# A change to a kernel

A Trainium2 kernel in raw Bass. Each change is traced through the code before it is run; then its result is given, and at the end why.

## The inputs

From the reference program:

~~~python
D_MODEL = 1024
BATCH = 1
SEQ = 256
DEPTH = 2
GRID_W = 64
CTX_LEN = 256
HEAD_DIM = 64
BLK = 128
WINDOW = 128
ROPE_THETA = 10000.0
EPS = 1e-6
NEG = -1e30
N_HEADS_A = 8
N_KV_A = 2
GROUP_A = N_HEADS_A // N_KV_A
N_HEADS_B = 8
N_KV_B = 2
GROUP_B = N_HEADS_B // N_KV_B
QA_W = N_HEADS_A * HEAD_DIM
KVA_W = N_KV_A * HEAD_DIM
QB_W = N_HEADS_B * HEAD_DIM
KVB_W = N_KV_B * HEAD_DIM
IN_AB = QA_W + 2 * KVA_W + QB_W + 2 * KVB_W
AB_SPLITS = (QA_W, QA_W + KVA_W, QA_W + 2 * KVA_W, QA_W + 2 * KVA_W + QB_W, QA_W + 2 * KVA_W + QB_W + KVB_W)
MIX_AB = QA_W + QB_W
N_HEADS_C = 8
DV_C = 2 * HEAD_DIM
IN_C = 3 * N_HEADS_C * DV_C
MIX_C = N_HEADS_C * DV_C
N_GROUPS = 4
EXPERTS_PER_GROUP = 8
N_EXPERTS = N_GROUPS * EXPERTS_PER_GROUP
TOP_K = 2
D_EXPERT = 512
N_EVEN = (DEPTH + 1) // 2
N_ODD = DEPTH // 2
NSA_HEADS = 8
NSA_KV_GROUPS = 2
NSA_HEAD_DIM = 64
NSA_BRANCHES = 3
CMP_BLOCK = 32
CMP_STRIDE = 16
CMP_HIDDEN = 256
SEL_BLOCK = 64
N_SELECT = 16
N_LOCAL = 2
MLA_HEADS = 8
def setup_inputs(seed=0):
    out = dict(first_inputs(seed))
    for name, value in second_inputs(seed + 1).items():
        if name != "x":
            out[name + "_2"] = value
    return out
def setup_inputs(seed=0):
    import zlib
    import numpy as np
    out = dict(_drawn_inputs(seed))
    spreads = {}
    factors = {'norm_mix': 3.235,
     'qn_a': 8.0,
     'kn_a': 8.0,
     'sink_a': 8.0,
     'qn_b': 8.0,
     'kn_b': 8.0,
     'qn_c': 6.568,
     'kn_c': 6.87,
     'lam_c': 2.722,
     'b_group': 5.61,
     'b_expert': 8.0,
     'cmp_pos_k_2': 7.8,
     'mla_q_norm_2': 8.0,
     'mla_kv_norm_2': 3.194,
     'nsa_out_norm_2': 4.353,
     'mla_out_norm_2': 4.192,
     'mlp_norm_2': 2.843}
    for name, (base, spread) in spreads.items():
        noise = np.random.default_rng([zlib.crc32(name.encode()), seed]).standard_normal(out[name].shape)
        drawn = base * np.exp(spread * noise) if base else spread * noise
        out[name] = __import__('jax').numpy.asarray(drawn.astype(out[name].dtype))
    for name, factor in factors.items():
        out[name] = (out[name] * factor).astype(out[name].dtype)
    return out
~~~

## The kernel

This version passes the check below. Parts that the changes do not touch are left out, as marked.

~~~python
from contextlib import ExitStack, contextmanager
import numpy as np
import concourse.bass as bass
from concourse import mybir
P = 128
D = 1024
KB = D // P
DEPTH = 2
SEQ = 256
CTX = 256
TOK = SEQ + CTX
HD = 64
# ... lines 13 to 27 left out
RING = 6
# ... lines 29 to 43 left out
    at, out = 0, {}
# ... lines 45 to 48 left out
def constants():
# ... lines 50 to 57 left out
    rows, cols = np.repeat(np.arange(4, dtype=np.float32), 64), np.tile(np.arange(64, dtype=np.float32), 4)
# ... lines 59 to 81 left out
        self.places, self.at, self.count, self.user = EARLY_PLACES, 0, 0, {}
    def resize(self, size):
        self.places, self.at = list(range(size)), 0
    def take(self):
        slot = self.places[self.at % len(self.places)]
        before = self.user.get(slot)
# ... lines 88 to 91 left out
class Tally:
    def __init__(self, sem, unit=1):
        self.sem, self.unit, self.n, self.laps = sem, unit, 0, []
    def value(self, back=0):
        value = (self.n - back) * self.unit
        if not self.laps:
            return max(value, 0)
        for i, per in self.laps:
            if per:
                value = value + i * (per * self.unit)
        return value
    def next(self, more=1):
        self.n += more
        return self.value()
@contextmanager
def laps(eng, trips, per):
    with eng.Fori(0, trips) as i:
# ... lines 109 to 112 left out
        for t, m in per.items():
            assert t.n - start[t] == m, (t.sem, t.n - start[t], m)
# ... lines 115 to 117 left out
def build(nc, t):
# ... lines 119 to 123 left out
    with ctx:
        def sb(name, shape, dt=f32):
            return ctx.enter_context(nc.sbuf_tensor(name, shape, dt))
        def sem(name):
            return ctx.enter_context(nc.semaphore(name))
        par, con = sb("par", [P, par_w]), sb("con", [P, con_w])
        ring = sb("ring", [P, RING, CHUNK])
        X = sb("X", [P, 4, D])
        hT = sb("hT", [P, KB, TOK])
        gate = sb("gate", [P, 2, 2, D])
        rows = sb("rows", [P, 4, D])
        arena = sb("arena", [P, 18432])
        psum = ctx.enter_context(nc.psum_tensor("psum", [P, 8, 512], f32))
        def pa(name, at=0, width=None):
            o, w = par_at[name]
            return par[:, o + at:o + at + (width or w - at)]
        def co(name, at=0, width=None):
# ... lines 141 to 143 left out
        cpad = sb("cpad", [P, KB, 32])
        modT = [sb(f"modT{l}", [P, 48, 2]) for l in range(DEPTH)]
        mod_sum = sb("mod_sum", [P, 8]).rearrange("p (k r) -> p k r", r=2)
        x_rows = nc.dram_tensor("x_rows", (EXPERTS * SLOTS + P, D), f32).ap()
        slot_base, spill, x_place = sb("slot_base", [P, EXPERTS]), sb("spill", [P, 1]), sb("x_place", [P, 8])
        x_index = sb("x_index", [P, 8], i32)
        scale1 = sb("scale1", [P, 2, KB, 2])
        gain = sb("gain", [P, 2, KB, 2])
        gain8 = sb("gain8", [P, 6, HD])
        nsink = sb("nsink", [P, 8])
        lam = sb("lam", [P, 8])
# ... lines 155 to 161 stand in the diff
        blank = arena[:, 17408:18432]
        qT = arena[:, 0:4096].rearrange("p (h n) -> p h n", h=8)
        kD = arena[:, 4096:6144].rearrange("p (g n) -> p g n", g=4)
        vA = arena[:, 8192:9216].rearrange("p (t n) -> p t n", t=4)
        probs = arena[:, 12288:14336].rearrange("p (b n) -> p b n", b=2)
# ... lines 167 to 169 left out
        inv_unit = sb("inv_unit", [P, 2, 4, 2])
        inv_rows = arena[:, 16384:16896]
        oA = rows
# ... lines 173 to 175 left out
        R = [rows[:, 0, 0:512], rows[:, 0, 512:1024]]
        SQ, TX, TA, TB = rows[:, 1, 0:512], rows[:, 1, 512:1024], rows[:, 2, 0:512], rows[:, 2, 512:1024]
        KDUP = [rows[:, 3, 0:256], rows[:, 3, 256:512]]
        TMP = rows[:, 3, 512:1024]
# ... lines 180 to 191 left out
        mark = sb("mark", [P, 2])
# ... lines 193 to 206 left out
        spare = gate[:, :, :, :].rearrange("p a b n -> p (a b n)")
        kM = spare[:, 0:2048].rearrange("p (h n) -> p h n", h=8)
        VM = spare[:, 2048:3072].rearrange("p (t n) -> p t n", t=2)
        kC = spare[:, 3072:3104].rearrange("p (g n) -> p g n", g=2)
        q_rows = [arena[:, 13312 + 768 * m:14080 + 768 * m] for m in range(2)]
        k_rows = [arena[:, 14848 + 768 * m:15616 + 768 * m] for m in range(2)]
        LATENT, QUERY, KEYS, WINDOW = (1280, IN2 - 1280), (0, 512), (512, 512), (1024, 256)
        hv = spare[:, 3136:3392].rearrange("p (j h n) -> p j h n", j=2, h=8)
# ... lines 215 to 220 stand in the diff
        def slot_at(i):
            if i < RING:
                return ring[:, i, :]
            if i < 8:
                return rows[:, 2 * (i - RING):2 * (i - RING) + 2, :].rearrange("p a n -> p (a n)")
            if i < 10:
                return gate[:, i - 8, :, :].rearrange("p a n -> p (a n)")
            return arena[:, 12288 + CHUNK * (i - 10):12288 + CHUNK * (i - 9)]
        gate_diag = [arena[:, o:o + 2048].rearrange("p (w k n) -> p w k n", w=2, k=KB) for o in (10240, 16384)]
        params_in, consts_in, x_in, out_done = (sem(n) for n in ("params_in", "consts_in", "x_in", "out_done"))
        zeroed = sem("zeroed")
        loaded = [sem(f"loaded{i}") for i in range(max(EARLY_PLACES) + 1)]
        used = sem("used")
        mm_v, v_free = sem("mm_v"), sem("v_free")
        mm_a, a_free = sem("mm_a"), sem("a_free")
        v_step, a_step, p_step = sem("v_step"), sem("a_step"), sem("p_step")
        c_ready, mod_row = sem("c_ready"), sem("mod_row")
        x_tile = sem("x_tile")
        x_ready, ss_ready, rs_done, xn_ready, gain_ready = (sem(n) for n in ("x_ready", "ss_ready", "rs_done", "xn_ready", "gain_ready"))
        hs_ready, hs_done, rows_ready = sem("hs_ready"), sem("hs_done"), sem("rows_ready")
        att_s, att_m, att_e, att_t, att_tv, att_ta, att_pv, att_o = (
            sem(n) for n in ("att_s", "att_m", "att_e", "att_t", "att_tv", "att_ta", "att_pv", "att_o"))
        ab_scored, ab_biased, ab_exp, ab_inverse, ab_spread, ab_copied, ab_turned, ab_tv, ab_ta, ab_pv, ab_out = (
            sem("ab_" + n) for n in ("scored", "biased", "exp", "inverse", "spread", "copied", "turned", "tv", "ta", "pv", "out"))
        c_scored, c_biased, c_exp, c_mixed, c_turned, c_ta, c_pv, c_out = (
            sem("c_" + n) for n in ("scored", "biased", "exp", "mixed", "turned", "ta", "pv", "out"))
        routed, exp_ready, chosen, pick_ready, sil_ready = (
            sem(n) for n in ("routed", "exp_ready", "chosen", "pick_ready", "sil_ready"))
        final_in, c_in = sem("final_in"), sem("c_in")
        cleared, blanked, x_zeroed, x_placed, x_scattered, x_turned = (sem(n) for n in ("cleared", "blanked", "x_zeroed", "x_placed", "x_scattered", "x_turned"))
# ... lines 251 to 256 stand in the diff
        def row(src, off, n):
            return src[off:off + n]
        def cols512(w, c):
            return [w[512 * h:512 * h + 512, 512 * c:512 * c + 512].rearrange("(k p) n -> p k n", p=P) for h in range(2)]
        def rows_of(w, k, at, n):
# ... lines 262 to 264 left out
        def rows256(w, c):
            return w[256 * c:256 * c + 256, :].rearrange("(k p) n -> p k n", p=P)
        def steps_ab():
            out = []
            for tile in (2, 3, 0, 1):
                nk = 512 if tile >= 2 else 256
                wide = 512 // nk
                for kind in range(2):
                    for j in range(4 // wide):
                        out.append(dict(tile=tile, nk=nk, wide=wide, kind=kind, pair=j * wide, kv=2 * kind + j * wide // 2,
# ... lines 275 to 313 left out
        AB = [dict(norm=[(0, 8, 0)], v=None, q=(0, 4, 0), k=None),
# ... lines 315 to 327 left out
        def _(pool):
# ... lines 329 to 332 left out
            ss, hs, step = Tally(ss_ready), Tally(hs_ready), Tally(p_step)
            step.n = 1
            def rsqrt(out, total, n):
                pool.tensor_scalar(out, total, EPS * n, None, ALU.add).then_inc(p_step, 1)
                pool.wait_ge(p_step, step.next())
                return pool.tensor_tensor(out, out, mhalf[:, 0:out.shape[-1]], ALU.pow)
            def rsqrt_rows(nt):
                pool.wait_ge(ss_ready, ss.next())
                rsqrt(rstd[:, 0, 0:nt], sumsq[:, 0, 0:nt], D).then_inc(rs_done, 1)
            def rsqrt_heads(jobs, n, width=8):
                for j in range(jobs):
                    pool.wait_ge(hs_ready, hs.next())
                    b = 1 + (hs.n - 1) % 2
                    rsqrt(rstd[:, b, 0:width], sumsq[:, b, 0:width], n).then_inc(hs_done, 1)
# ... lines 347 to 350 left out
            def mixes(l):
                for m in range(2):
                    pool.wait_ge(mix_ready, 2 * l + m + 1)
                    rsqrt(rstd[:, 1 + m, 0:2], sumsq[:, 1 + m, 0:2], 512).then_inc(mix_done, 1)
# ... lines 355 to 391 left out
        def _(act):
            c_w = par_at["c"][1]
            act.dma_start(par[:, 0:c_w], t["params"][:, 0:c_w]).then_inc(c_in, 16)
            act.dma_start(par[:, c_w:], t["params"][:, c_w:]).then_inc(params_in, 16)
            jobs, chunks = Tally(mm_a), Tally(used)
# ... lines 397 to 400 left out
            def so_far(sem):
                return own.setdefault(sem.name, Tally(sem)).next()
            def next_bank():
                job[0] += 1
                return psum[:, 4 + (job[0] - 1) % 4, :]
# ... lines 406 to 422 left out
            def gates(l):
                for w in range(2):
                    for r in range(2 - l):
                        for h in range(2):
                            act.wait_ge(mm_a, jobs.next())
                            bank = next_bank()
                            act.activation(gate[:, w, r, 512 * h:512 * h + 512], bank, ACT.Copy).then_inc(a_free, 1)
                            act.wait_ge(a_free, so_far(a_free))
            def norm(n, which, tiles):
                act.wait_ge(gain_ready, n + 1)
                for r in (1, 0)[2 - len(tiles) // 2:]:
                    cols = slice(SEQ * (len(tiles) // 2 - 1 - r), SEQ * (len(tiles) // 2 - r))
                    for k in (2, 6):
                        act.wait_ge(mm_a, jobs.next())
# ... lines 437 to 442 left out
            def norm2(g):
                for m in range(2):
                    act.wait_ge(mm_a, jobs.next())
# ... lines 446 to 457 left out
            def project2(l):
                act.wait_ge(zeroed, 2)
                def latent_T(m):
                    act.wait_ge(mm_a, jobs.next())
# ... lines 462 to 466 left out
                def query_T(m):
                    act.wait_ge(mm_a, jobs.next())
                    act.activation(qT2[:, :, P * m:P * m + P], next_bank().rearrange("p (h n) -> p h n", h=4), ACT.Copy).then_inc(a_free, 1)
                def up_T(dst, m):
                    for j in range(2):
                        act.wait_ge(mm_a, jobs.next())
                        bank = next_bank()
                        act.activation(dst[0:MLA_D, 4 * j:4 * j + 4, P * m:P * m + P],
                                       bank[0:MLA_D, :].rearrange("p (h n) -> p h n", h=4), ACT.Copy).then_inc(a_free, 1)
                def keys_T(which, m):
                    act.wait_ge(mm_a, jobs.next())
                    act.activation(kSD[:, which, :, P * m:P * m + P], next_bank()[:, 0:256].rearrange("p (g n) -> p g n", g=2), ACT.Copy).then_inc(a_free, 1)
                def compressed_T(m):
                    act.wait_ge(mm_a, jobs.next())
# ... lines 481 to 483 left out
                    act.activation(dst[64:128], src[64:128, :, :, 1], ACT.Copy).then_inc(a_free, 1)
                    act.activation(mark[:, 1:2], par[:, 0:1], ACT.Copy).then_inc(kv_turned, 1)
# ... lines 486 to 500 left out
                chunks.n += 10
                act.wait_ge(used, chunks.next(4))
                bank = next_bank()
# ... lines 504 to 507 left out
            def mlp():
                for c in range(8):
                    act.wait_ge(mm_a, jobs.next())
                    bank = next_bank()
                    f = aT[:, 4 * c:4 * c + 2, :]
                    act.activation(f, bank.rearrange("p (f n) -> p f n", f=2), ACT.Relu).then_inc(a_step, 1)
# ... lines 514 to 519 stand in the diff
                    b = AB[j // 4]
                    act.wait_ge(mm_a, jobs.next())
                    bank = next_bank()
                    _, nq, q0 = b["q"]
                    inst = act.activation(qT[:, q0:q0 + nq, cols], bank[:, 0:P * nq].rearrange("p (h n) -> p h n", h=nq), ACT.Copy)
                    if b["k"]:
                        g0 = b["k"][1]
                        inst = act.activation(kD[:, g0:g0 + 2, cols], bank[:, 256:512].rearrange("p (g n) -> p g n", g=2), ACT.Copy)
                    inst.then_inc(a_free, 1)
                    act.wait_ge(a_free, so_far(a_free))
            def heads_c():
                for c in range(4):
                    for tile in range(4) if c >= 2 else (2, 3):
                        act.wait_ge(mm_a, jobs.next())
                        bank = next_bank().rearrange("p (h n) -> p h n", h=4)
                        if c < 2:
                            cols = slice(P * (tile - 2), P * (tile - 2) + P)
                            act.activation(qC[:, 4 * c:4 * c + 4, cols], bank, ACT.Copy).then_inc(a_free, 1)
                            act.wait_ge(a_free, so_far(a_free))
                        else:
                            act.activation(kT[:, 4 * c - 8:4 * c - 4, P * tile:P * tile + P], bank, ACT.Copy).then_inc(a_free, 1)
                            act.wait_ge(a_free, so_far(a_free))
            def attention(groups):
# ... lines 543 to 555 left out
                for n in range(len(groups)):
                    act.wait_ge(att_t, turned.next())
                    if width(groups[n]) == 1024:
                        act.activation(probsT[:, (turned.n - 1) % 2, 512:1024], psum[:, 5, :], ACT.Copy).then_inc(att_ta, 1)
                        act.wait_ge(att_ta, so_far(att_ta))
                    else:
                        act.activation(mark[:, 1:2], par[:, 0:1], ACT.Copy).then_inc(att_ta, 1)
# ... lines 563 to 565 left out
            def attention_ab():
# ... lines 567 to 577 left out
                def evac(n):
                    if AB_STEPS[n]["nk"] == 512:
                        act.wait_ge(ab_turned, n + 1)
                        act.activation(probsT[:, n % 2, 512:1024], psum[:, 5, :], ACT.Copy).then_inc(ab_ta, 1)
                def spread(g):
# ... lines 583 to 585 left out
                    act.activation(inv_rows, psum[:, 7, :], ACT.Copy).then_inc(ab_copied, 1)
# ... lines 587 to 597 left out
            def attention_c():
# ... lines 599 to 605 left out
                def result(n):
                    tile, h = C_STEPS[n]
                    act.wait_ge(c_pv, n + 1)
                    act.activation(oA[:, tile, P * h:P * h + P], psum[:, 6 + n % 2, 0:P], ACT.Copy, scale=rden[:, n % 4, 0:1]).then_inc(c_out, 1)
                exps(0)
                exps(1)
                for n in range(len(C_STEPS)):
                    act.wait_ge(c_turned, n + 1)
                    act.activation(probsT[:, n % 2, 0:512], psum[:, 4 + n % 2, :], ACT.Copy).then_inc(c_ta, 1)
# ... lines 615 to 623 left out
            def outputs_T(nt, gains=None):
                for k in range(1, KB, 2):
                    act.wait_ge(mm_a, jobs.next())
                    bank = next_bank()
                    scale = 1.0 if gains is None else gains[:, 0:1]
                    act.activation(hT[:, k, 0:P * nt], bank[:, 0:P * nt], ACT.Copy, scale=scale).then_inc(a_free, 1)
                    act.wait_ge(a_free, so_far(a_free))
            def moe(l):
# ... lines 632 to 640 left out
                for tile in range(nt):
                    for h in range(2):
                        act.wait_ge(mm_a, jobs.next())
                        bank = next_bank()
                        act.activation(hrow[:, tile, :].rearrange("p (k q) -> p q k", k=KB)[:, 64 * h:64 * h + 64, :],
                                       bank.rearrange("p (q k) -> p q k", k=KB), ACT.Copy).then_inc(a_free, 1)
# ... lines 647 to 650 left out
                def gathered(b):
                    for h in range(2):
                        act.wait_ge(mm_a, jobs.next())
                        act.activation(xgT[:, b, 4 * h:4 * h + 4, :], psum[:, 5 + h, :].rearrange("p (k n) -> p k n", k=4),
                                  ACT.Copy).then_inc(a_free, 1)
# ... lines 656 to 658 left out
                with laps(act, PAIRS // 2, {jobs: 6, chunks: 24, own[sil_ready.name]: 2, own[a_free.name]: 6}):
                    for b in range(2):
                        act.wait_ge(used, chunks.next(4))
# ... lines 662 to 664 left out
                        act.wait_ge(mm_a, jobs.next())
                        act.activation(ySlot[:, 0:512], psum[:, 7, :], ACT.Copy).then_inc(a_free, 1)
# ... lines 667 to 669 left out
                product, mine = Tally(s["product"]), Tally(s["a"])
# ... lines 671 to 673 left out
                with laps(act, nt, {product: 5 * EXPERTS, mine: 3 * EXPERTS}) as r:
                    with act.If(count > r):
                        with laps(act, EXPERTS, {product: 5, mine: 3}):
                            act.wait_ge(s["product"], product.next())
                            act.activation(xgT[:, 0], psum[:, 5:7, :].rearrange("p a (k n) -> p (a k) n", k=4), ACT.Copy).then_inc(s["a"], 1)
                            act.wait_ge(s["a"], so_far(s["a"]))
                            act.wait_ge(s["product"], product.next())
                            act.activation(siluG, psum[:, 4, :], ACT.Silu).then_inc(s["a"], 1)
                            act.wait_ge(s["a"], so_far(s["a"]))
                            act.wait_ge(s["product"], product.next(2))
                            act.activation(ySlot[:, 0:512], psum[:, 7, :], ACT.Copy).then_inc(s["a"], 1)
# ... lines 685 to 717 left out
        def _(dve):
            jobs, chunks = Tally(mm_v), Tally(used)
# ... lines 720 to 724 left out
            def so_far(sem):
                return own.setdefault(sem.name, Tally(sem)).next()
            def next_bank():
                job[0] += 1
                return psum[:, (job[0] - 1) % 4, :]
# ... lines 730 to 757 left out
            def mod_rows(c, at=0):
                for x in (c, c + 1):
                    dve.wait_ge(used, chunks.next(2))
# ... lines 761 to 1203 left out
            def late_rows(l, nt, count):
                s = late[l]
                product, silu, steps = Tally(s["product"]), Tally(s["a"]), {s[n].name: Tally(s[n]) for n in ("v", "step", "round", "added")}
# ... lines 1207 to 1240 left out
                                    dve.tensor_tensor(f, f, psum[:, 2 * tile + h, :], ALU.add).then_inc(s["added"], 1)
                                    dve.wait_ge(s["added"], so_far(s["added"]))
                    dve.end_ifs()
            def moe(l):
# ... lines 1245 to 1265 left out
                def add_pair():
                    for tile in range(nt):
                        for h in range(2):
                            dve.wait_ge(mm_v, jobs.next())
# ... lines 1270 to 1299 left out
                dve.memset(mark[:, 0:1], 0.0).then_inc(late[l]["free"], 1)
# ... lines 1301 to 1307 left out
                with laps(dve, PAIRS // 2, {jobs: 2 * (per_pair - 2), chunks: 24, silus: 2, **mine}) as i:
                    for b in range(2):
                        add_pair()
                        dve.wait_ge(used, chunks.next(8))
# ... lines 1312 to 1315 left out
                        dve.wait_ge(mm_v, jobs.next())
# ... lines 1317 to 1319 left out
                        dve.wait_ge(mm_v, jobs.next())
# ... lines 1321 to 1326 left out
                        dve.wait_ge(used, chunks.next(4))
# ... lines 1328 to 1339 left out
                dve.memset(mark[:, 0:1], 0.0).then_inc(x_ready, 1)
# ... lines 1341 to 1343 left out
            def row_T(m, g):
                dve.wait_ge(mm_v, jobs.next())
                scaled_T(hT[:, 0:4, P * m:P * m + P], next_bank(), g).then_inc(v_free, 1)
                dve.wait_ge(v_free, so_far(v_free))
            def output_T(l, j):
                m, h = j // 2, j % 2
                dve.wait_ge(o_turned, 4 * l + j + 1)
                scaled_T(hT[:, 4 * h:4 * h + 4, P * m:P * m + P], psum[:, turn_bank(l, j), :], G_MIX + KB * l + 4 * h).then_inc(o_taken, 1)
            def mixed_output(l):
                output_T(l, 3)
                dve.wait_ge(mix_done, 2 * l + 2)
                for h in range(2):
                    for m in range(2):
                        for c in range(2):
                            if m:
                                dve.wait_ge(used, chunks.next(1))
                            else:
                                dve.wait_ge(mm_v, jobs.next())
                            x = X[:, 2 + m, 512 * c:512 * c + 512]
                            dve.scalar_tensor_tensor(x, next_bank(), rstd[:, 1 + m, h:h + 1], x, ALU.mult, ALU.add).then_inc(v_free, 1)
                            dve.wait_ge(v_free, so_far(v_free))
                            if h and c:
                                dve.memset(mark[:, 0:1], 0.0).then_inc(x_tile, 1)
# ... lines 1367 to 1369 left out
                dve.memset(mark[:, 0:1], 0.0).then_inc(x_ready, 1)
# ... lines 1371 to 1380 left out
            def project2(l):
                def taken(m, n=2):
                    if m:
                        dve.wait_ge(used, chunks.next(n))
                    else:
                        dve.wait_ge(mm_v, jobs.next())
                    return next_bank()
                def kept(m, block):
                    bank = taken(m)
                    at, w = block
                    dve.tensor_scalar(PR[:, m, at:at + w], bank[:, 0:w], rstd[:, 0, m:m + 1], None, ALU.mult).then_inc(v_free, 1)
# ... lines 1392 to 1395 left out
                def step(inst):
                    inst.then_inc(v_step, 1)
                    dve.wait_ge(v_step, so_far(v_step))
# ... lines 1399 to 1415 left out
                def query(m):
                    bank = taken(m)
                    dve.tensor_scalar(TX, bank, rstd[:, 0, m:m + 1], None, ALU.mult).then_inc(v_free, 1)
# ... lines 1419 to 1460 left out
                dve.memset(mark[:, 0:1], 0.0).then_inc(routed, 1)
# ... lines 1462 to 1478 left out
                chunks.n += 4
            def compress():
                dve.wait_ge(mm_v, jobs.next())
                bank = next_bank()
                t4 = bank[:, 0:P].rearrange("p (j s n) -> p s j n", j=2, s=2)
                dve.tensor_copy(hidT[:, 0:2, 0:30], t4[:, 0, :, 0:30])
                for j in range(2):
                    src = t4[:, 1, j, 0:30].rearrange("p (g i) -> p g i", g=2)[:, :, None, :].to_broadcast([P, 2, 2, 15])
# ... lines 1487 to 1489 left out
                dve.wait_ge(v_free, so_far(v_free))
                dve.wait_ge(mm_v, jobs.next())
                bank = next_bank()
                kc = bank[:, 0:30].rearrange("p (g i) -> p g i", g=2)
                dve.tensor_copy(kC[:, :, 0:15], kc)
# ... lines 1495 to 1501 stand in the diff
                    f = aT[:, 4 * c + 2:4 * c + 4, :]
                    dve.tensor_scalar(f, bank.rearrange("p (f n) -> p f n", f=2), 0.0, None, ALU.max).then_inc(v_step, 1)
# ... lines 1504 to 1524 stand in the diff
                dve.wait_ge(rs_done, norms_done.next())
                dve.wait_ge(final_in, 16)
                for m in range(2):
                    dve.tensor_scalar(rows[:, m, :], X[:, 2 + m, :], rstd[:, 0, m:m + 1], D ** 0.5, ALU.mult, ALU.mult).then_inc(v_step, 1)
                    dve.wait_ge(v_step, so_far(v_step))
                    dve.tensor_tensor(rows[:, m, :], rows[:, m, :], arena[:, 0:D], ALU.mult).then_inc(x_ready, 1)
# ... lines 1531 to 1559 left out
            add_output(0, [2, 3])
            moe(1)
            for l in range(DEPTH):
                for m in range(2):
                    row_T(m, G_ATTN + KB * l)
                project2(l)
# ... lines 1566 to 1572 stand in the diff
            v_done, a_done = Tally(v_free), Tally(a_free)
            vi, ai, slots = [0], [0], Slots()
            chunk_in = [Tally(s, 16) for s in loaded]
            xn_in, rws, outs, picks = Tally(xn_ready), Tally(rows_ready), Tally(att_o), Tally(pick_ready)
            expd, tv, ta = Tally(att_e), Tally(att_tv), Tally(att_ta)
            mixed, choice, x_done = Tally(mod_row), Tally(chosen), Tally(x_tile)
            x_done.n = 4 + 4 + 2
            def v_bank():
                v_done.n += 1
                vi[0] += 1
                return psum[:, (vi[0] - 1) % 4, :]
            def a_bank():
                a_done.n += 1
                ai[0] += 1
                return psum[:, 4 + (ai[0] - 1) % 4, :]
            def weights(n):
                out = []
                for _ in range(n):
                    slot, _ = slots.take()
                    pe.wait_ge(loaded[slot], chunk_in[slot].next())
                    out.append(slot_at(slot))
                return out
# ... lines 1595 to 1598 left out
            def mod_block(out, w, signal=None):
                for k in range(KB):
                    j = k % 4
                    inst = pe.matmul(out[32 * j:32 * j + 32, :], cpad[:, k, :], w[k], start=k < 4, stop=k >= 4)
                    if signal is used and k == 3:
                        inst.then_inc(used, 1)
# ... lines 1605 to 1615 left out
            def mod_folds(c, at=0):
                for x in (c, c + 1):
# ... lines 1618 to 1620 left out
                    folded(bank, mrow[:, at + x % 2, :]).then_inc(mm_v, 1)
# ... lines 1622 to 1631 left out
            def norm(nt):
                for half in range(nt // 2):
                    pe.wait_ge(xn_ready, xn_in.next(2))
                    for k in range(0, KB, 2):
# ... lines 1636 to 1644 left out
                        inst.then_inc(mm_a if k % 4 else mm_v, 1)
# ... lines 1646 to 1654 left out
            def columns512(w, m, last):
                pe.wait_ge(v_free, v_done.value(back=3))
                bank = v_bank()
                for k in range(KB):
                    inst = pe.matmul(bank, hT[:, k, P * m:P * m + P], w[k], start=k == 0, stop=k == KB - 1)
                    if last and k == 3:
                        inst.then_inc(used, 1)
                inst.then_inc(used if last else mm_v, 1)
# ... lines 1663 to 1685 left out
            def turn_ab(c, tile):
# ... lines 1687 to 1691 left out
                s0, nq, _ = AB[c]["q"]
# ... lines 1693 to 1716 left out
            def mixed_output(l):
                pe.wait_ge(o_taken, 4 * l + 3)
                for h in range(2):
# ... lines 1720 to 1722 left out
                    for m in range(2):
                        for c in range(2):
# ... lines 1725 to 1728 left out
                            inst.then_inc(used if m else mm_v, 1)
# ... lines 1730 to 1733 left out
            def attention(l, groups):
# ... lines 1735 to 1738 left out
                def scores(n):
# ... lines 1740 to 1743 left out
                    order = range(len(g["scores"]))
                    if g.get("parted"):
                        order = [u for pair in zip(order[:len(order) // 2], order[len(order) // 2:]) for u in pair]
# ... lines 1747 to 1907 left out
            def late_products(l, nt):
                s = late[l]
                loads, rows_v, rows_a, added = Tally(s["loaded"], 16), Tally(s["v"]), Tally(s["a"]), Tally(s["added"])
                chunk = [ring[:, j, :] for j in range(6)]
                up = [[chunk[2 * a + k // 4].rearrange("p (k n) -> p k n", k=4)[:, k % 4, :] for k in range(KB)] for a in range(2)]
# ... lines 1913 to 1916 left out
                with laps(pe, nt, {t: EXPERTS * n for t, n in per.items()}) as r:
                    with pe.If(count > r):
                        with laps(pe, EXPERTS, per):
# ... lines 1920 to 1949 left out
                            inst.then_inc(s["product"], 1)
                            pe.wait_ge(s["added"], added.next(2 * nt))
                    pe.end_ifs()
            def moe(l):
# ... lines 1954 to 1964 left out
                inst.then_inc(mm_v, 1)
# ... lines 1966 to 1983 left out
                inst.then_inc(mm_v, 1)
# ... lines 1985 to 2005 left out
                def up(out, b):
                    for k in range(KB):
                        if k in (0, 4):
                            w = weights(2)
                        for e in range(2):
# ... lines 2011 to 2013 left out
                            if k in (3, 7):
                                inst.then_inc(used, 1)
                def add_pair():
                    pe.wait_ge(v_free, v_done.value())
                    pe.wait_ge(a_free, a_done.value())
                    for m in range(nt):
                        for h in range(2):
                            pe.wait_ge(v_free, v_done.value(back=3))
                            bank = v_bank()
                            pe.matmul(bank, shareT[:, m, :], ySlot[:, 512 * h:512 * h + 512], start=True, stop=True).then_inc(mm_v, 1)
# ... lines 2024 to 2034 left out
                with laps(pe, PAIRS // 2, tallies):
                    for b in range(2):
# ... lines 2037 to 2051 left out
                        inst.then_inc(mm_v, 1)
# ... lines 2053 to 2059 left out
                        inst.then_inc(mm_v, 1)
                        pe.wait_ge(v_free, v_done.value(back=1))
                        outs = [psum[:, 7, :], v_bank()]
                        for f in range(4):
                            if f in (0, 2):
                                w = weights(2)
                            for h in range(2):
                                for e in range(2):
# ... lines 2068 to 2070 left out
                                    if h and f % 2:
                                        inst.then_inc(used, 1)
# ... lines 2073 to 2090 left out
            def project2():
                def blocks(x, w=P):
                    return [x[:, w * j:w * j + w] for j in range(x.shape[-1] // w)]
                def rows_of_block(w, n, m):
                    pe.wait_ge(v_free, v_done.value(back=3))
                    bank = v_bank()
                    for k in range(KB):
                        inst = pe.matmul(bank[:, 0:n], hT[:, k, P * m:P * m + P], w[k // 4][:, k % 4, :], start=k == 0, stop=k == KB - 1)
                        if m and k == 3:
                            inst.then_inc(used, 1)
                    inst.then_inc(used if m else mm_v, 1)
# ... lines 2102 to 2104 left out
                def queries_up(w, m):
                    for a, b in ((0, 512), (512, 768)):
# ... lines 2107 to 2110 left out
                        inst.then_inc(used if m and a else mm_v, 1)
                def kv_up(w, m):
                    for j in range(2):
# ... lines 2114 to 2116 left out
                        inst.then_inc(used if m and j else mm_v, 1)
# ... lines 2118 to 2140 left out
                up = weights(1)[0][:, 0:1024]
# ... lines 2142 to 2161 left out
                for c in range(16):
                    for s in range(2):
                        inst = pe.matmul(bank[32 * s:32 * s + 30, 0:256], XB[:, s, c].rearrange("p g i -> p (g i)"),
                                         w[2 * (c // 8) + s].rearrange("p (c n) -> p c n", c=8)[:, c % 8, :], start=c == 0, stop=c == 15)
                        if c % 8 == 7:
                            inst.then_inc(used, 1)
                window_T(1)
            def compress():
                pe.wait_ge(a_free, a_done.value())
                pe.wait_ge(v_free, v_done.value(back=3))
                bank = v_bank()
                for j in range(2):
                    inst = pe.transpose(bank[:, 64 * j:64 * j + 62], hid[0:62, P * j:P * j + P], ident[0:62, 0:62])
                inst.then_inc(mm_v, 1)
                pe.wait_ge(v_free, v_done.value())
                pe.wait_ge(v_free, v_done.value(back=3))
                bank = v_bank()
                k2 = pa("cmp_w2k", at=256 * layer[0], width=256).rearrange("p (j n) -> p j n", j=2)
                v2 = pa("cmp_w2v", at=P * layer[0], width=P).rearrange("p (j n) -> p j n", j=2)
                for j in range(2):
                    pe.matmul(bank[:, 0:30], k2[:, j, :], hidT[:, j, 0:30], start=j == 0, stop=j == 1)
                for j in range(2):
                    inst = pe.matmul(bank[:, 64:128], hv[:, j].rearrange("p h n -> p (h n)"), v2[:, j, :], start=j == 0, stop=j == 1)
# ... lines 2185 to 2191 stand in the diff
                    w = k512(weights(2))
                    for b in range(2):
                        if b:
                            pe.wait_ge(v_free, v_done.value(back=3))
                            bank = v_bank()
                        else:
                            pe.wait_ge(a_free, a_done.value(back=3))
                            bank = a_bank()
                        for f in range(2):
                            at = P * (2 * b + f)
                            for k in range(KB):
                                inst = pe.matmul(bank[:, SEQ * f:SEQ * f + SEQ], w[k][:, at:at + P], hT[:, k, 0:SEQ],
                                                 start=k == 0, stop=k == KB - 1)
                                if b and f and k == 3:
                                    inst.then_inc(used, 1)
# ... lines 2207 to 2226 stand in the diff
            for c in (0, 2):
                mod_products(c)
                mod_folds(c)
            norm(4)
            heads(3, lambda c: all4, turn_ab, modulate=True)
            slots.resize(RING)
# ... lines 2233 to 2247 left out
            moe(1)
            for l in range(DEPTH):
                row_T(0)
                row_T(1)
                project2()
# ... lines 2253 to 2259 stand in the diff
            slots = Slots()
            def load(src):
                slot, before = slots.take()
                if before is not None:
                    freed.n = before + 1
                    sp.wait_ge(used, freed.value())
                dst = slot_at(slot)[:, 0:src.shape[1] * src.shape[2]].rearrange("p (k n) -> p k n", k=src.shape[1])
                sp.dma_start(dst, src).then_inc(loaded[slot], 16)
            def matrix(w, cols, first=0):
                for c in range(first, cols):
                    for src in cols512(w, c):
                        load(src)
            def experts(l):
                def chunk(pair, j):
                    expert = bass.ds(2 * pair + j % 2, 1)
                    if j < 8:
                        load(rows_of(t["w1" if j < 4 else "w3"][l, expert], KB, 4 * (j // 2 % 2), 4))
                    else:
                        load(rows_of(t["w2"][l, expert], 4, 2 * ((j - 8) // 2), 2))
# ... lines 2279 to 2312 left out
                with laps(sp, nt, {free: EXPERTS}) as r:
                    with sp.If(rounds > r):
                        freed.n = slots.count
                        sp.wait_ge(used, freed.value())
# ... lines 2317 to 2328 left out
            def project2(l):
                def block_of(at, w):
                    for h in range(2):
                        load(t["w_in_2"][l, 512 * h:512 * h + 512, at:at + w].rearrange("(k p) n -> p k n", p=P))
                block_of(*LATENT)
                block_of(*QUERY)
                load(t["w_q_up_2"][l].rearrange("(k p) n -> p k n", p=P))
                load(t["w_kv_up_2"][l].rearrange("(k p) n -> p k n", p=P))
                block_of(*KEYS)
                block_of(*WINDOW)
            def compress(l):
                for h in range(2):
                    for w in ("cmp_w1_k_2", "cmp_w1_v_2"):
# ... lines 2342 to 2349 stand in the diff
            matrix(t["w_mod"][0], 4, 2)
            for c in range(3):
                matrix(t["w_in_ab"][0], c + 1, c)
                matrix(t["w_mod"][0], 6 + 2 * c, 4 + 2 * c)
                matrix(t["w_mod"][1], 2 * c + 2, 2 * c)
            slots.resize(RING)
# ... lines 2356 to 2371 left out
            for m in range(2):
                sp.wait_ge(x_ready, 9 + m)
                sp.dma_start(t["out"][0, P * m:P * m + P, :], rows[:, m, :]).then_inc(out_done, 16)
# ... lines 2375 to 2420 left out
~~~

## The check

Each version is built for the chip and then run in the instruction-level simulator with its race detector on. The run must end, and the outputs must be finite and agree with the reference within bounds. A version can fail by a data race, a semaphore race, a deadlock, NaN or inf, wrong values, a read of memory that it has not written, or a refusal by the build. The simulator fills memory that was never written with NaN and refuses most reads of bytes that still belong to an earlier tile.

## Change 1, to the kernel above

~~~diff
--- before.py
+++ after.py
@@ -155,7 +155,7 @@
         sub8 = sb("sub8", [P, 1])
         sumsq = sb("sumsq", [P, 3, 8])
         rstd = sb("rstd", [P, 3, 8])
-        rstd2 = sb("rstd2", [P, 2])
+        rstd2 = sb("rstd2", [P, 3])
         mhalf = sb("mhalf", [P, 8])
         nbias, psums, esink, rden, mx = (sb(n, [P, 4, 8]) for n in ("nbias", "psums", "esink", "rden", "mx"))
         mrow = arena[:, 9216:11264].rearrange("p (b n) -> p b n", b=4)
@@ -215,6 +215,10 @@
         gs = spare[:, 3392:3440].rearrange("p (t n) -> p t n", t=2)
         kpe = spare[:, 3440:3504].rearrange("p (t n) -> p t n", t=2)
         aT = arena[:, 8192:16384].rearrange("p (f n) -> p f n", f=32)
+        tok_sums = arena[:, 0:8192].rearrange("p (s f n) -> p s f n", s=4, f=16)
+        half_sums = [x.rearrange("p a n -> p (a n)").rearrange("p (s n) -> p s n", s=4)
+                     for x in (rows[:, 0:2, :], rows[:, 2:4, :], hT[:, 0:4, :], hT[:, 4:8, :])]
+        PRODUCTS = dict(p1=0, p2=1, p3=2, p5=3, p7=4, p6=5, p4=7)
         g2 = sb("g2", [P, 56])
         G_ATTN, G_Q, G_KV, G_MIX, G_MLP = 0, 16, 20, 22, 38
         x_slots = [hT[:, 2 * b:2 * b + 2, :].rearrange("p a n -> p (a n)") for b in range(2)]
@@ -251,6 +255,7 @@
         x_fetched = [sem(f"x_fetched{b}") for b in range(2)]
         diag_ready = sem("diag_ready")
         kv_turned = sem("kv_turned")
+        half_in, half_ready, half_used, relu_done, sums_ready = (sem(n) for n in ("half_in", "half_ready", "half_used", "relu_done", "sums_ready"))
         o_turned, o_taken, mix_ready, mix_done = (sem(n) for n in ("o_turned", "o_taken", "mix_ready", "mix_done"))
         rounds_ready = sem("rounds_ready")
         late = [{n: sem(f"late_{n}{l}") for n in ("loaded", "free", "product", "v", "a", "step", "round", "added")} for l in range(2)]
@@ -514,6 +519,7 @@
                     act.wait_ge(a_step, so_far(a_step))
                     act.activation(f, f, ACT.Square).then_inc(a_free, 1)
                     act.wait_ge(a_free, so_far(a_free))
+                    act.activation(mark[:, 1:2], par[:, 0:1], ACT.Copy).then_inc(relu_done, 1)
             def heads_ab():
                 for j in range(12):
                     cols = slice(P * (j % 4), P * (j % 4) + P)
@@ -1495,7 +1501,18 @@
                 dve.tensor_tensor(vBD, bank[:, None, 64:128].to_broadcast([P, 8, HD]),
                                   co("block_diag")[:, :, None].to_broadcast([P, 8, HD]), ALU.mult).then_inc(v_free, 1)
                 dve.wait_ge(v_free, so_far(v_free))
-            def mlp():
+            def mlp(l):
+                def step(inst):
+                    inst.then_inc(v_step, 1)
+                    dve.wait_ge(v_step, so_far(v_step))
+                def token_sums(c):
+                    at, up = slice(4 * c, 4 * c + 4), slice(16 + 4 * c, 20 + 4 * c)
+                    s1, s2, s3, s4 = (tok_sums[:, s, at, :] for s in range(4))
+                    dve.wait_ge(relu_done, 8 * l + c + 5)
+                    dve.tensor_tensor(s3, aT[:, at, 0:P], aT[:, at, P:SEQ], ALU.subtract)
+                    step(dve.tensor_tensor(s1, aT[:, at, P:SEQ], aT[:, up, P:SEQ], ALU.add))
+                    step(dve.tensor_tensor(s2, s1, aT[:, at, 0:P], ALU.subtract))
+                    dve.tensor_tensor(s4, aT[:, up, 0:P], s2, ALU.subtract).then_inc(sums_ready, 1)
                 for c in range(8):
                     dve.wait_ge(used, chunks.next(2))
                     bank = next_bank()
@@ -1504,21 +1521,59 @@
                     dve.wait_ge(v_step, so_far(v_step))
                     dve.tensor_tensor(f, f, f, ALU.mult).then_inc(v_free, 1)
                     dve.wait_ge(v_free, so_far(v_free))
+                    if c >= 4:
+                        token_sums(c - 4)
                 dve.wait_ge(rs_done, norms_done.next())
-                dve.tensor_tensor(rstd2[:, :], rstd[:, 0, 0:2], rstd[:, 0, 0:2], ALU.mult).then_inc(v_step, 1)
-                dve.wait_ge(v_step, so_far(v_step))
-                for m in range(2):
-                    for h in range(2):
-                        if m and h:
-                            dve.wait_ge(used, chunks.next(16))
-                        else:
-                            dve.wait_ge(mm_v, jobs.next())
-                        bank = next_bank()
-                        x = X[:, 2 + m, 512 * h:512 * h + 512]
-                        dve.scalar_tensor_tensor(x, bank, rstd2[:, m:m + 1], x, ALU.mult, ALU.add).then_inc(v_free, 1)
-                        dve.wait_ge(v_free, so_far(v_free))
+                step(dve.tensor_tensor(rstd2[:, 0:2], rstd[:, 0, 0:2], rstd[:, 0, 0:2], ALU.mult))
+                step(dve.tensor_scalar(rstd2[:, 2:3], rstd2[:, 1:2], -1.0, None, ALU.mult))
+                ready = Tally(half_ready)
+                ready.n = 64 * l
+                for c in range(8):
+                    dve.wait_ge(half_in, 8 * l + c + 1)
+                    lower, upper = (slot_at((50 * l + 34 + 2 * c + h) % RING).rearrange("p (k n) -> p k n", k=2) for h in range(2))
+                    for j in range(2):
+                        i = 2 * c + j
+                        if i >= 4:
+                            dve.wait_ge(half_used, 14 * l + i - 3)
+                        b11, b12, b21, b22 = lower[:, j, 0:512], lower[:, j, 512:1024], upper[:, j, 0:512], upper[:, j, 512:1024]
+                        t1, t2, t3, t4 = (half_sums[i % 4][:, s, :] for s in range(4))
+                        dve.tensor_tensor(t1, b12, b11, ALU.subtract).then_inc(half_ready, 1)
+                        dve.tensor_tensor(t3, b22, b12, ALU.subtract).then_inc(half_ready, 1)
+                        dve.wait_ge(half_ready, ready.next(2))
+                        dve.tensor_tensor(t2, b22, t1, ALU.subtract).then_inc(half_ready, 1)
+                        dve.wait_ge(half_ready, ready.next())
+                        dve.tensor_tensor(t4, t2, b21, ALU.subtract).then_inc(half_ready, 1)
+                        dve.wait_ge(half_ready, ready.next())
+                def product(n):
+                    return psum[:, PRODUCTS[n], :]
+                def added(m, h, what, r):
+                    x = X[:, 2 + m, 512 * h:512 * h + 512]
+                    step(dve.scalar_tensor_tensor(x, what, rstd2[:, r:r + 1], x, ALU.mult, ALU.add))
+                def arrived(m):
                     dve.memset(mark[:, 0:1], 0.0).then_inc(x_tile, 1)
                     dve.wait_ge(x_tile, so_far(x_tile))
+                u2, u3 = spare[:, 0:512], spare[:, 512:1024]
+                dve.wait_ge(mm_v, jobs.next())
+                added(0, 0, product("p1"), 0)
+                step(dve.tensor_copy(u2, product("p1")))
+                dve.wait_ge(mm_v, jobs.next())
+                step(dve.tensor_tensor(u2, u2, product("p6"), ALU.add))
+                dve.wait_ge(mm_v, jobs.next())
+                step(dve.tensor_tensor(u3, u2, product("p7"), ALU.add))
+                added(0, 1, u2, 0)
+                dve.wait_ge(mm_v, jobs.next())
+                added(0, 1, product("p5"), 0)
+                step(dve.tensor_tensor(u2, u3, product("p5"), ALU.add))
+                dve.wait_ge(mm_v, jobs.next())
+                added(0, 1, product("p3"), 0)
+                dve.wait_ge(used, chunks.next(15))
+                added(0, 0, product("p2"), 0)
+                arrived(0)
+                added(1, 1, u2, 1)
+                added(1, 0, u3, 1)
+                dve.wait_ge(used, chunks.next(1))
+                added(1, 0, product("p4"), 2)
+                arrived(1)
                 dve.memset(mark[:, 0:1], 0.0).then_inc(x_ready, 1)
                 dve.wait_ge(x_ready, so_far(x_ready))
             def final_norm():
@@ -1566,7 +1621,7 @@
                 compress()
                 attention(l, groups_2())
                 mixed_output(l)
-                mlp()
+                mlp(l)
             final_norm()
         @block.tensor
         def _(pe):
@@ -2185,7 +2240,7 @@
                 inst.then_inc(mm_v, 1)
                 layer[0] += 1
             layer = [0]
-            def mlp():
+            def mlp(l):
                 pe.wait_ge(v_free, v_done.value())
                 pe.wait_ge(a_free, a_done.value())
                 for c in range(8):
@@ -2207,20 +2262,43 @@
                         inst.then_inc(used if b else mm_a, 1)
                 pe.wait_ge(v_free, v_done.value())
                 pe.wait_ge(a_free, a_done.value())
-                banks = [v_bank() for _ in range(4)]
-                for c in range(16):
-                    w = weights(1)[0].rearrange("p (k n) -> p k n", k=2)
-                    order = [(f, m) for f in range(2) for m in range(2)]
-                    if c == 15:
-                        order = [(f, m) for m in range(2) for f in range(2)]
-                    for f, m in order:
-                        for h in range(2):
-                            inst = pe.matmul(banks[2 * m + h], aT[:, 2 * c + f, P * m:P * m + P], w[:, f, 512 * h:512 * h + 512],
-                                             start=c == 0 and f == 0, stop=c == 15 and f == 1)
-                            if f and m and h:
-                                inst.then_inc(used, 1)
-                            elif f and c == 15:
-                                inst.then_inc(mm_v, 1)
+                assert 4 + ai[0] % 4 != PRODUCTS["p4"]
+                for c in range(8):
+                    lower, upper = (x.rearrange("p (k n) -> p k n", k=2) for x in weights(2))
+                    for j in range(2):
+                        i = 2 * c + j
+                        pe.wait_ge(sums_ready, 4 * l + i // 4 + 1)
+                        a11, a12, a22 = aT[:, i, 0:P], aT[:, 16 + i, 0:P], aT[:, 16 + i, P:SEQ]
+                        s1, s2, s3, s4 = (tok_sums[:, s, i, :] for s in range(4))
+                        t1, t2, t3, t4 = (half_sums[i % 4][:, s, :] for s in range(4))
+                        ready = 64 * l + 4 * i
+                        def product(n, a, b, needs=0):
+                            if needs:
+                                pe.wait_ge(half_ready, ready + needs)
+                            return pe.matmul(psum[:, PRODUCTS[n], :], a, b, start=i == 0, stop=i == 15)
+                        p1 = product("p1", a11, lower[:, j, 0:512])
+                        if j == 0:
+                            p1.then_inc(half_in, 1)
+                        if i < 15:
+                            p2 = product("p2", a12, upper[:, j, 0:512])
+                            if i:
+                                p2.then_inc(half_used, 1)
+                            product("p3", s4, upper[:, j, 512:1024])
+                            product("p5", s1, t1, 1)
+                            product("p7", s3, t3, 2)
+                            p4 = product("p4", a22, t4, 4)
+                            p6 = product("p6", s2, t2)
+                            if j:
+                                p4.then_inc(used, 1)
+                                p6.then_inc(used, 1)
+                        else:
+                            p1.then_inc(mm_v, 1)
+                            product("p6", s2, t2, 3).then_inc(mm_v, 1)
+                            product("p7", s3, t3, 2).then_inc(mm_v, 1)
+                            product("p5", s1, t1, 1).then_inc(mm_v, 1)
+                            product("p3", s4, upper[:, j, 512:1024]).then_inc(mm_v, 1)
+                            product("p2", a12, upper[:, j, 0:512]).then_inc(used, 1)
+                            product("p4", a22, t4, 4).then_inc(used, 1)
             all4 = [0, 1, 2, 3]
             pe.wait_ge(c_ready, 1)
             pe.wait_ge(consts_in, 16)
@@ -2253,7 +2331,7 @@
                 compress()
                 attention(l, groups_2())
                 mixed_output(l)
-                mlp()
+                mlp(l)
         @block.sync
         def _(sp):
             freed = Tally(used)
@@ -2342,8 +2420,9 @@
                         load(t[w][l, 1024 * h:1024 * h + 1024, :].rearrange("(k p) n -> p k n", p=P))
             def mlp(l):
                 matrix(t["w_ff1_2"][l], 8)
-                for c in range(16):
+                for c in range(8):
                     load(rows256(t["w_ff2_2"][l], c))
+                    load(rows256(t["w_ff2_2"][l], 8 + c))
             matrix(t["w_mod"][0], 2)
             sp.dma_start(X[:, 2:4, :], t["x"][0].rearrange("(t p) n -> p t n", p=P)).then_inc(x_in, 16)
             sp.dma_start(X[:, 0:2, :], t["ctx"][0].rearrange("(t p) n -> p t n", p=P)).then_inc(x_in, 16)
~~~

### Trace

1. Hunks in order.
- `rstd2` grows from [P,2] to [P,3].
- Views: `tok_sums` on arena 0:8192, four `half_sums` of 2048 columns on `rows` and `hT`, and `PRODUCTS` on banks 0,1,2,3,4,5,7.
- Five semaphores: `half_in, half_ready, half_used, relu_done, sums_ready`.
- ACT `mlp`: a `mark` copy increments `relu_done` per c.
- DVE `mlp(l)`: token sums, half sums of the weights, and combination through `u2,u3` in `spare[:, 0:1024]`.
- PE `mlp(l)`: seven products per i over 16 trips. Both callers pass l.
- SP: ff2 chunks load in the order c, 8+c.

2. Algebra. A11, A12 are token half 0 with f 0..15, 16..31; A21, A22 are half 1. The code forms s1=A21+A22, s2=s1−A11, s3=A11−A21, s4=A12−s2, t1=B12−B11, t2=B22−t1, t3=B22−B12, t4=t2−B21. This is Winograd's form: C11=p1+p2, u2=p1+p6, u3=u2+p7, C12=u2+p5+p3, C21=u3−p4, C22=u3+p5. DVE adds p1, p2 into (0,0); u2, p5, p3 into (0,1); u3+p5 into (1,1) via `step(dve.tensor_tensor(u2, u3, product("p5"), ALU.add))`; and u3 plus p4 times `rstd2[:, 2:3]` = −rstd² into (1,0). The signs agree. The old u2 has already been added to (0,1) when it is overwritten.

3. Indices. Lower chunk c, sub-block j, holds weight rows 256c+128j, so f=2c+j=i; upper is chunk 8+c, so f=16+i. i=0 uses f 0,16; i=7 uses 7,23; i=15 uses 15,31. These match `aT[:, i]`, `aT[:, 16 + i]`. SP alternates lower and upper, and `weights(2)` takes them in that order.

4. Does DVE name the same ring slots as PE? Its index is (50l+34+2c+h)%6. Printed SP loads per layer: project2 10, compress 4, ff1 16, ff2 16; mixed output frees 4 chunks by its `used` increments (m=1, h and c). So 14+4+16=34 precede ff2, and the layer totals 50. Layer 0 must start at slot 0 after `slots.resize(RING)`. The loads between are left out. By sizes, w_out_ab 4, w_in_c 12 and w_out_c 4 give 20; the w_mod columns not loaded earlier (10,11 of layer 0 and 6..11 of layer 1) give 16; 36 is 0 mod 6, and the experts' 6 per expert are multiples of 6. The constant is consistent with that count, though the lines are not visible.

5. Token sums. For c=0 (loop c=4) DVE waits `relu_done` 8l+5, the fifth ACT trip. ACT's copy comes after `act.wait_ge(a_free, ...)`, so its square of f 16,17 has landed; DVE's own f 18,19 were awaited on `v_free`. Last: c=3 waits 8l+8. s2 reads s1 after `step`, s4 reads s2 after `step`. s3 has no increment, but DVE is strict FIFO per the Trainium skill's TensorE page, and s4 follows two awaited steps. PE waits `sums_ready` 4l+i//4+1: i=0 wants 1, i=7 wants 2, i=15 wants 4.

6. Half sums, cross-engine data. PE waits both `loaded` slots, then p1 at j=0 increments `half_in`; DVE waits 8l+c+1, so its ring reads follow both DMAs. t1 and t3 are independent; `ready.next(2)` precedes t2, then t4 waits again. PE needs 1 for p5, 2 for p7, 4 for p4, and for i < 15 p6 follows p4. At i=0, l=0 those are 1,2,4; at i=15, l=1: 64+60+4=128, equal to 64 per layer times two. The increments come from one FIFO queue, so a value names one instruction.

7. Reuse of `half_sums`. i=4 waits `half_used` 1: p2 of i=1, issued after every product of i=0. i=15 waits 12: p2 of i=12, after all of i=11. PE increments for i=1..14, 14 per layer, matching `14 * l`. MATMULs complete in program order, so earlier reads are over.

8. Slot release. For j=1, p4 has waited for all four DVE operations, so lower is free at the first `used`, upper at the second; p6 reads neither chunk. At i=15, p2's `used` frees only lower: its DVE readers t1, t3 were awaited by p6's need of 3. p4's frees upper after t4. Count: 2 per c, 16; DVE takes 15+1. Equal.

9. Can it block? DVE i=4 needs p2 of i=1; PE i=1 needs half sums of i=1 only for later products. DVE c needs p1 of c, which needs loads, sums and, since PE issues in order, the half sums of earlier i. The ring holds three pairs, so loading runs ahead. `rs_done` comes from pool and does not depend on these products. No cycle appears.

10. Semaphore tallies. Old `mm_v` was 3, now PE gives 5 (p1,p6,p7,p5,p3) and DVE takes 5 in that order. PE's four `v_bank()` calls and DVE's four `v_free` increments vanish together, as do four `next_bank` advances, so bank cursors stay level. `x_tile` still gets two and `x_ready` one.

11. PSUM. Before the products PE waits all `v_free` and `a_free`, so banks 0..5 and 7 are drained. DVE reads p1 in bank 0 while PE writes bank 5: different banks. Does layer 1's `row_T(0)` write a live bank after `arrived(0)`? Only p4 in bank 7 is still unread then; v banks are 0..3, and the assert keeps the next a bank off 7. `row_T(1)` needs `arrived(1)`, after p4. The value of `ai` depends on left-out calls. Every DVE instruction has at most one PSUM tensor, and its SBUF tensors start at partition 0.

12. Overwritten buffers. `hT`: DVE reaches the half loop after the last ff1 `used`, so PE has finished reading it. t4 of i=15 sits in `hT[:, 4:8]`; the next layer's writes there wait for transposes issued after p4. `rows`: the norm is complete at `rs_done`, and the mixed output's reads precede ff1. `spare[:, 0:1024]` overlays kM, whose PE reads precede p1's increment; layer 1 rewrites it after `arrived(1)`.

13. Arena 0:8192 is the largest new footprint. Attention reads of `qT2`/`kSD` precede ff1 on PE. Two questions stay: `final_norm` reads `arena[:, 0:D]` after `final_in`, whose DMA and its wait are left out; if it started before the products end it would collide. Also `act.wait_ge(zeroed, 2)` is not per layer, and what was zeroed is left out, so padding under `tok_sums` or `u2` cannot be checked. Neither can be decided from printed lines.

14. `rstd2` columns are all written under `step` before use. `w_ff2` products accumulate start at i=0, stop at i=15, each in its own bank.

15. Weighing. Printed counts, orders and algebra all close. The riskiest new access is DVE reading ring chunks, ordered by `half_in` on p1 and released only after `pe.wait_ge(half_ready, ready + needs)`. The final gain's load into arena 0:1024 is the main unseen exposure and would be a data race. The forecast is a pass with that reservation.

Verdict before the run: it passes the check (chance of passing: 64 in 100).

### Result

The version passed the check. It also gave the right result on a Trainium2 chip.

## Why change 1 passed

A near version failed with a data race:

~~~text
RaceCondition: Single-core race (core 0)
WRITE(ring) without proper synchronization with prior op READ(ring) which is DVE instruction #1478, but this WRITE is only synchronized with DVE instructions through #1477. The current op is SDMA packets on HWDGE queue of SP (qSPDynamicHW) engines 0,1,2,3,4,5,6,7,8,9,10,11,12,13,14,15 (#517 on engine 0).
Prior Instruction I-4489 : DVE TensorTensor wait:S[half_ready]>=7 out=[dt.float32@rows_set+3584:[[4096, 128], [1, 512]]] in=[dt.float32@rows_set+2560:[[4096, 128], [1, 512]], dt.float32@ring_set+11264:[[12288, 128], [1, 512]]] op=AluOpType.subtract  update:S[half_ready]++1
[cut]
~~~

From that version to this one:

~~~diff
--- before.py
+++ after.py
@@ -1535,5 +1535,5 @@
                         i = 2 * c + j
                         if i >= 4:
-                            dve.wait_ge(half_used, 15 * l + i - 3)
+                            dve.wait_ge(half_used, 14 * l + i - 3)
                         b11, b12, b21, b22 = lower[:, j, 0:512], lower[:, j, 512:1024], upper[:, j, 0:512], upper[:, j, 512:1024]
                         t1, t2, t3, t4 = (half_sums[i % 4][:, s, :] for s in range(4))
@@ -2281,13 +2281,15 @@
                             p1.then_inc(half_in, 1)
                         if i < 15:
-                            product("p2", a12, upper[:, j, 0:512])
+                            p2 = product("p2", a12, upper[:, j, 0:512])
+                            if i:
+                                p2.then_inc(half_used, 1)
                             product("p3", s4, upper[:, j, 512:1024])
                             product("p5", s1, t1, 1)
-                            p7 = product("p7", s3, t3, 2)
-                            p6 = product("p6", s2, t2, 3)
+                            product("p7", s3, t3, 2)
+                            p4 = product("p4", a22, t4, 4)
+                            p6 = product("p6", s2, t2)
                             if j:
-                                p7.then_inc(used, 1)
+                                p4.then_inc(used, 1)
                                 p6.then_inc(used, 1)
-                            product("p4", a22, t4, 4).then_inc(half_used, 1)
                         else:
                             p1.then_inc(mm_v, 1)
~~~

The easiest place to break was the release of the ring slots, because DVE now reads the weight chunks alongside PE. The fourth half sum, `dve.tensor_tensor(t4, t2, b21, ALU.subtract)`, is the last DVE reader of the upper chunk. In this version `p4 = product("p4", a22, t4, 4)` waits for all four increments of `half_ready`. Only then do p4 and the p6 behind it perform their `used` increments. The Trainium skill says MATMULs complete in program order, so SP's reload is ordered after t4. At i=15, p4 carries the final `used` itself.

The near version put `used` on p7 and on `product("p6", s2, t2, 3)`, with p4 behind them. A need of 3 covers t1, t3 and t2, not t4. The message names that gap: the DVE read waits `half_ready` 7, which is t4 at i=1 (four from i=0, then 6, then 7). Its input `ring_set+11264` is 5·2048+1024, slot 5, column 1024, so `b21` of j=1. Its output `rows_set+3584` is 2048+1536, t4 of `half_sums[1]`. SP's write was ordered only through #1477; t4 was #1478. The deciding rule, that a slot may be released only after every reader has finished, follows from the code and the message.

The trace in hindsight. Step 8 decided it: "p4 has waited for all four DVE operations", so both `used` increments follow t4's read; that is exactly what the near version lacked. Step 4's slot base, steps 11 and 12 in part (the later use of the a banks, the rewrite of kM) and step 13 rested on left-out lines. The message shows what the slot formula yields at one place: 34+1=35 gives slot 5 at l=0, the slot t4 reads. That address comes from the formula itself, so that SP had put the right chunk there rests on the pass with right values. The checker's pass settles for the checker step 13's doubts over the `final_in` load and `zeroed`; the right chip result is consistent with that.

To carry over. When a second engine starts reading a DMA ring buffer, check that each increment that releases a slot follows the last read by every engine, counting which of that engine's operations the releasing instruction has actually waited for.
